# A change to a kernel

A Trainium2 kernel in raw Bass. Each change is traced through the code before it is run; then its result is given, and at the end why.

## The inputs

From the reference program:

~~~python
D_MODEL = 1024
BATCH = 1
SEQ = 256
DEPTH = 1
SC_WIDTH = D_MODEL // 4
SC_GROUPS = 4
SC_KERNEL = 3
SB_HEAD_DIM = 64
SB_HEADS = (D_MODEL // 4) // SB_HEAD_DIM
SB_WIDTH = SB_HEADS * SB_HEAD_DIM
SB_BLOCK = 128
SSM_INNER = D_MODEL // 2
SSM_HEAD_DIM = 64
SSM_HEADS = SSM_INNER // SSM_HEAD_DIM
SSM_GROUPS = 2
SSM_STATE = 64
SSM_CONV = 4
SSM_CHUNK = 256
SSM_CONV_DIM = SSM_INNER + 2 * SSM_GROUPS * SSM_STATE
N_BRANCH = 3
FFN_HIDDEN = -(-8 * D_MODEL // (3 * 256)) * 256
NORM_EPS = 1e-6
N_MOD = 6
PROJ_SIZES = (SC_WIDTH, SC_WIDTH, SC_WIDTH,
              SB_WIDTH, SB_WIDTH, SB_WIDTH,
              SSM_INNER, SSM_CONV_DIM, SSM_HEADS,
              D_MODEL, D_MODEL, D_MODEL)
IN_PROJ = sum(PROJ_SIZES)
MIX_WIDTH = D_MODEL
ATTN_WIDTH = MIX_WIDTH // 2
POOL_WIDTH = MIX_WIDTH - ATTN_WIDTH
N_HEADS = 8
HEAD_DIM = ATTN_WIDTH // N_HEADS
DILATED_BRANCHES = ((128, 1), (512, 4), (2048, 16))
MAX_SPAN = 2048
Q_BLOCK = 128
POOL_WINDOWS = (2, 4, 8, 16)
def setup_inputs(seed=0):
    out = dict(first_inputs(seed))
    for name, value in second_inputs(seed + 1).items():
        if name != "x":
            out[name + "_2"] = value
    return out
def setup_inputs(seed=0):
    import zlib
    import numpy as np
    out = dict(_drawn_inputs(seed))
    spreads = {}
    factors = {'ssm_conv_b': 8.0,
     'ssm_d': 6.394,
     'ssm_norm_w': 4.662,
     'b_ada_2': 5.412,
     'norm1_g_2': 5.341,
     'pool_scale_2': 3.599,
     'norm2_g_2': 3.697}
    for name, (base, spread) in spreads.items():
        noise = np.random.default_rng([zlib.crc32(name.encode()), seed]).standard_normal(out[name].shape)
        drawn = base * np.exp(spread * noise) if base else spread * noise
        out[name] = __import__('jax').numpy.asarray(drawn.astype(out[name].dtype))
    for name, factor in factors.items():
        out[name] = (out[name] * factor).astype(out[name].dtype)
    return out
~~~

## The kernel

This version passes the check below. Parts that the changes do not touch are left out, as marked.

~~~python
from collections import deque
from contextlib import ExitStack
import numpy as np
import concourse.bass as bass
from concourse import mybir
ALU = mybir.AluOpType
ACT = mybir.ActivationFunctionType
F32 = mybir.dt.float32
F32R = mybir.dt.float32r
U32 = mybir.dt.uint32
X = mybir.AxisListType.X
P = 128
D = 1024
# ... lines 14 to 18 left out
FB = 22
PAIRS = FB // 2
# ... lines 21 to 65 left out
for _name, _n in (("c", 8), ("c2", 8), ("mod_b", 96), ("g_pre_mix", 8), ("g_pre_ffn", 8), ("g_post_mix", 8),
                  ("g_post_ffn", 8), ("norm1", 8), ("norm2", 8), ("ssm_b", 6), ("ssm_w", 24), ("sc_w", 6),
                  ("ssm_norm", 4), ("pool_scale", 4), ("ssm_d", 4), ("dt_b", 8), ("a_log", 8),
                  ("ident", P), ("tri", P), ("ones", P), ("suffix", P), ("w_dt", 64),
# ... lines 70 to 75 left out
def build(nc, stream, mod_w, small, x, band, final_g, experts, out):
    with ExitStack() as ctx:
# ... lines 78 to 107 left out
        diag = sb("diag", D)
# ... lines 109 to 116 left out
        ps = ctx.enter_context(nc.psum_tensor("ps", [P, 8, 512], F32))
        BM, BX = 2, 7
# ... lines 119 to 125 left out
        def c_(name, a=0, b=None):
            lo, hi = SMALL[name]
            return sm[:, lo + a:(hi if b is None else lo + b)]
# ... lines 129 to 141 left out
        def early_bank(j):
            return (BM, BX, BM, BM)[j]
# ... lines 144 to 183 left out
        diag2 = mod_sum[:, 4 * T:4 * T + D]
# ... lines 185 to 192 left out
        final_row = diag[:, :]
# ... lines 194 to 216 left out
        gated, x_half, x_sq, x_mean, x_root = sem("gated"), sem("x_half"), sem("x_sq"), sem("x_mean"), sem("x_root")
# ... lines 218 to 220 left out
        diag_ready, row_mm, row_ready = sem("diag_ready"), sem("row_mm"), sem("row_ready")
# ... lines 222 to 234 left out
        silu_done, hid_ready, hid_step = sem("silu_done"), sem("hid_ready"), sem("hid_step")
# ... lines 236 to 324 left out
        @block.tensor
        def _(pe):
            mm = nc.tensor.matmul
            def arrived(kind, j):
                u = AT[kind, j]
                if kind == "wq":
                    pe.wait_ge(query_in[j], 16)
                    return query_w[j]
                if (kind, j) == ("wo2", 2):
                    pe.wait_ge(wo2_in, 16)
                    return spare[:, :]
                pe.wait_ge(w_in[u % RING], 16 * (u // RING + 1))
                return slot[u % RING]
            def mod_sum_over_partitions(m, columns=None):
                for b in range(2):
                    if m < MOD_EARLY and not columns:
                        at = 8 * (m % 2) + 2 * (m // 2) + b
                        o = ps[:, early_bank(m // 2), at:at + 1]
                    else:
                        o = columns[b] if columns else ps[:, BM, 2 * m + b:2 * m + b + 1]
                    at = T * sum_place(m) + b * P
                    last = mm(o, mod_sum[:, at:at + P], c_("ones", 0, 1),
                              start=True, stop=True)
                last.then_inc(mod_used, 1)
            def mod_units(*ms):
                for m in ms:
                    pe.wait_ge(mod_summed, m + 1)
                    if m in MOD_READS:
                        pe.wait_ge(mod_read, MOD_EARLY // 2 + MOD_READS.index(m))
                    elif m in (4, 6):
                        pe.wait_ge(mod_read, (1, 3)[m // 2 - 2])
                    mod_sum_over_partitions(m)
            def gemm_T(w, bank, rhs, new=None):
                for b in range(2):
                    for k in range(KC):
                        if new is not None and b == 0:
                            hT_chunk(new, k)
                        at = (b * KC + k) * P
                        last = mm(ps[:, bank, b * T:(b + 1) * T], w[:, at:at + P], rhs[:, k, :],
                                  start=(k == 0), stop=(k == KC - 1))
                return last
            def parts(kind, j):
                u = AT[kind, j]
                pe.wait_ge(lo_dve, u - SPLIT0 + 1)
                pe.wait_ge(lo_pool, u - SPLIT0 + 1)
                return w_hi[u % RING], w_lo[u % RING]
            def mm3(o, lhs, rhs, start, stop, **kw):
                mm(o, lhs[1], rhs[0], start=start, stop=False, **kw)
                mm(o, lhs[0], rhs[1], start=False, stop=False, **kw)
                return mm(o, lhs[0], rhs[0], start=False, stop=stop, **kw)
            hT_parts = (hT_h, hT_l)
            def gemm3_T(w, bank):
                for b in range(2):
                    for k in range(KC):
                        at = (b * KC + k) * P
                        last = mm3(ps[:, bank, b * T:(b + 1) * T], [v[:, at:at + P] for v in w],
                                   [v[:, k, :] for v in hT_parts], k == 0, k == KC - 1)
                return last
            evacs = [0]
            def bank_free():
                n = evacs[0]
                evacs[0] += 1
                if n >= 2:
                    pe.wait_ge(evac, n - 1)
                return n % 2
            def proj_T(kind, j):
                w = arrived(kind, j)
                gemm_T(w, bank_free(), hT).then_inc(unit_done, 1)
            def transposes(n):
                for t in range(NT):
                    pe.wait_ge(xn_ready, NT * n + t + 1)
                    for k in range(KC):
                        last = nc.tensor.transpose(ps[:, B3 + k // 2, (k % 2) * T + t * P:(k % 2) * T + (t + 1) * P],
                                                   xn[:, t, k * P:(k + 1) * P], c_("ident"))
                        if t == NT - 1 and k % 2:
                            last.then_inc(x_T, 1)
            def hT_chunk(n, k):
                if n == 0:
                    pe.wait_ge(hT_act, k + 1)
                elif k >= 4:
# ... lines 405 to 415 stand in the diff
                    broadcast_half(n, h)
            def wide(kind, j, lhs):
                w = arrived(kind, j)
                bank = B3 + 2 * (j // 2)
                for t in range(NT):
                    for k in range(4):
                        kk = 4 * (j % 2) + k
                        last = mm(ps[:, bank + t, :], lhs[:, kk, t * P:(t + 1) * P], w[:, 512 * k:512 * k + 512],
                                  start=(kk == 0), stop=(kk == KC - 1))
                last.then_inc(unit_done, 1)
            pe.wait_ge(small_in, 16)
            mod_units(0, 1)
            transposes(0)
            def xbc_part(j, *ks):
                w = arrived("xbc", j)
                for b in range(2):
                    for k in ks:
                        pe.wait_ge(hT_act, k + 1)
                        at = (b * KC + k) * P
                        last = mm(ps[:, (0, 1, BX)[j], b * T:(b + 1) * T], w[:, at:at + P], hT[:, k, :],
                                  start=(k == 0 and b == 0), stop=(k == KC - 1), skip_group_check=True)
                if KC - 1 in ks:
                    last.then_inc(unit_done, 1)
            xbc_part(0, 0, 1)
            mod_units(2, 3)
            xbc_part(0, 2, 3)
            mod_units(4, 5)
            xbc_part(1, 0, 1, 2, 3)
            xbc_part(0, 4, 5)
            xbc_part(1, 4, 5)
            mod_units(6, 7)
            pe.wait_ge(mod_read, 2)
            xbc_part(2, 0, 1)
            xbc_part(0, 6, 7)
            xbc_part(1, 6, 7)
            xbc_part(2, 2, 3, 4, 5, 6, 7)
            evacs[0] = 3
            proj_T("sc", 0)
            pe.wait_ge(evac, 3)
            for t in range(NT):
                for k in range(KC):
                    last = mm(ps[:, BX, 8 * t:8 * t + 8], hT[:, k, t * P:(t + 1) * P],
                              c_("w_dt", 8 * k, 8 * k + 8), start=(k == 0), stop=(k == KC - 1))
            last.then_inc(dt_mm, 1)
            for j in range(1, 3):
                proj_T("sc", j)
            for j in range(2):
                proj_T("qk", j)
            w = arrived("v", 0)
            bank = bank_free()
            for t in range(NT):
                for k in range(KC):
                    last = mm(ps[:, bank, t * T:(t + 1) * T], hT[:, k, t * P:(t + 1) * P], w[:, k * T:(k + 1) * T],
                              start=(k == 0), stop=(k == KC - 1))
            last.then_inc(unit_done, 1)
            def sb_scores(h, part, stop):
                r = slice(64 * (h % 2), 64 * (h % 2) + 64)
                q, k = qk[r, h // 2, :], qk[r, 2 + h // 2, :]
                if part == 0:
                    return mm(ps[:, B3 + h, 0:T], k[:, 0:P], q[:, :], start=True, stop=stop)
                return mm(ps[:, B3 + h, T:T + P], k[:, P:T], q[:, P:T], start=True, stop=stop)
            pe.wait_ge(evac, 8)
            for h in range(4):
                sb_scores(h, 0, True)
                last = sb_scores(h, 1, True)
            last.then_inc(sb_z, 1)
            for j in range(2):
                proj_T("z", j)
            for j in range(12):
                proj_T("gl", j)
                if j == 3:
                    mod_units(*range(8, 12))
                if j == 2:
                    pe.wait_ge(sb_lk, 1)
                    for h in range(4):
                        sb_scores(h, 0, False)
                        mm(ps[:, B3 + h, P:T], c_("ones"), sbl[:, h, T:T + P], start=False, stop=False)
                        mm(ps[:, B3 + h, 0:T], c_("suffix"), sbl[:, h, 0:T], start=False, stop=True)
                        sb_scores(h, 1, False)
                        last = mm(ps[:, B3 + h, T:T + P], c_("suffix"), sbl[:, h, T:T + P], start=False, stop=True)
                    last.then_inc(sb_sum, 1)
                if j == 4:
                    for t in range(NT):
# ... lines 499 to 501 left out
                        for b in range(4):
                            last = nc.tensor.transpose(ps[:, BX, b * P:(b + 1) * P], xbc[:, b, t * P:(t + 1) * P],
                                                       c_("ident"))
                        last.then_inc(xs_T, 1)
                if j == 5:
                    pe.wait_ge(a_ready, 1)
                    pe.wait_ge(x_tok_ready, NT)
                    acs = ps[:, BX, 0:16]
                    mm(acs[:, 0:8], c_("tri"), dtb[:, 16:24], start=True, stop=True)
                    mm(acs[:, 8:16], c_("ones"), dtb[:, 16:24], start=True, stop=False)
                    mm(acs[:, 8:16], c_("tri"), dtb[:, 24:32], start=False, stop=True).then_inc(acs_col_mm, 1)
                if j == 6:
# ... lines 514 to 516 left out
                    for h in range(4):
                        r = slice(64 * (h % 2), 64 * (h % 2) + 64)
                        o = ps[r, BX, (h // 2) * T:(h // 2) * T + T]
# ... lines 520 to 549 left out
                if j == 9:
                    pe.wait_ge(ysq_ready, 1)
                    pe.wait_ge(sb_y, 1)
                    for g in range(2):
                        for b in range(2):
                            last = mm(ps[:, BX, g * T:(g + 1) * T], c_("ones"), ysq[:, 2 * g + b, :], start=(b == 0),
                                      stop=(b == 1))
                    last.then_inc(ysum_mm, 1)
            mod_units(*range(16, 20))
            pe.wait_ge(ya_ready, 1)
            pe.wait_ge(yc_ready, 1)
            for j in range(4):
                if j == 1:
                    pe.wait_ge(yms, 1)
                    pe.wait_ge(evac, 23)
                if j >= 2:
                    pe.wait_ge(merged, j - 1)
                w = arrived("br", j)
                banks = (3, 4, 5) if j % 2 == 0 else (6, 7, 0)
                at = 0
                for n, (y, kc) in enumerate(((ya, 2), (yb, 2), (yc, 4))):
                    for b in range(2):
                        for k in range(kc):
                            last = mm(ps[:, banks[n], b * T:(b + 1) * T], w[:, at:at + P], y[:, k, :],
                                      start=(k == 0), stop=(k == kc - 1))
                            at += P
                last.then_inc(unit_done, 1)
            pe.wait_ge(merged, 4)
            for j in range(2):
                wide("wo", j, mT)
                broadcast_half(0, j)
            wo_rest = [arrived("wo", j) for j in (2, 3)]
            for t in range(NT):
                for j in range(2):
                    for k in range(4):
                        kk = 4 * j + k
                        last = mm(ps[:, B3 + 2 + t, :], mT[:, kk, t * P:(t + 1) * P],
                                  wo_rest[j][:, 512 * k:512 * k + 512], start=(kk == 0), stop=(kk == KC - 1))
                    if t == 1:
                        last.then_inc(unit_done, 1)
                if t == 0:
                    last.then_inc(y_tile, 1)
            def tile_transposes(n, t):
                pe.wait_ge(xn_ready, NT * n + t + 1)
                for k in range(KC):
                    last = nc.tensor.transpose(ps[:, B3 + t + 2 * (k // 4), (k % 4) * P:(k % 4 + 1) * P],
                                               xn[:, t, k * P:(k + 1) * P], c_("ident"))
                    if t == 1 and k % 4 == 3:
                        last.then_inc(x_T, 2)
            tile_transposes(1, 0)
            mod_units(*range(20, 24))
            tile_transposes(1, 1)
            def gate_up(j, bank):
                gemm3_T(parts("gu", j), bank).then_inc(unit_done, 1)
            def down(w, first, final):
                for a in range(2):
                    for b in range(2):
                        f, t = (b, a) if final else (a, b)
                        for n in range(2):
                            cols_f = slice(f * D + 512 * n, f * D + 512 * n + 512)
                            last = mm3(ps[:, B3 + 2 * n + t, :],
                                       [v[:, f, t * P:(t + 1) * P] for v in (hid_h, hid_l)],
                                       [v[:, cols_f] for v in w], first and f == 0, final and f == 1,
                                       skip_group_check=True)
                    if final and a == 0:
                        last.then_inc(y_tile, 1)
                last.then_inc(unit_done, 1)
            def first_two(kind, new):
                both = (parts(kind, 0), parts(kind, 1))
                for k in (0, 4, 1, 5, 2, 6, 3, 7):
                    hT_chunk(new, k)
                    for j, w in enumerate(both):
                        for b in range(2):
                            at = (b * KC + k) * P
                            last = mm3(ps[:, j, b * T:(b + 1) * T], [v[:, at:at + P] for v in w],
                                       [v[:, k, :] for v in hT_parts], k == 0 and b == 0, k == KC - 1,
                                       skip_group_check=True)
                        if k == KC - 1:
                            last.then_inc(unit_done, 1)
            first_two("gu", 1)
            pe.wait_ge(hid_ready, 1)
            gate_up(2, 0)
            mod_units(*range(24, MOD_FRONT))
            pe.wait_ge(hid_ready, 2)
# ... lines 634 to 640 stand in the diff
                    pe.wait_ge(lo_dve, 3 * i + (u0 - SPLIT0 + 1 - 6))
                    pe.wait_ge(lo_pool, 3 * i + (u0 - SPLIT0 + 1 - 6))
                    return w_hi[u0 % RING], w_lo[u0 % RING]
                w = parts_of(0)
                pe.wait_ge(hid_ready, 2 * i - 1)
                gemm3_T(w, 0).then_inc(unit_done, 1)
                for n in range(2):
                    pe.wait_ge(mod_summed, 2 * i + (27 + n))
                    mod_sum_over_partitions(n, [ps[:, BM, bass.ds(4 * i + (52 + 2 * n + b), 1)] for b in range(2)])
                w = parts_of(1)
# ... lines 651 to 662 stand in the diff
                pe.wait_ge(evac, 23 + j - 1)
                gemm3_T(w, j % 2).then_inc(unit_done, 1)
            def token_part(kind, j, t, bank):
                w = parts(kind, j)
                for k in range(4):
                    kk = 4 * j + k
                    last = mm3(ps[:, bank, :], [v[:, kk, t * P:(t + 1) * P] for v in hT_parts],
                               [v[:, 512 * k:512 * k + 512] for v in w], kk == 0, kk == KC - 1)
                return last
            def att_scores(b):
                pe.wait_ge(evac, 27)
                if b:
                    pe.wait_ge(at_read, b)
                for n in range(4):
                    h = 4 * b + n
                    r = slice(64 * (h % 2), 64 * (h % 2) + 64)
                    q, k = qk2[r, h // 2, :], qk2[r, 4 + h // 2, :]
                    mm(ps[:, B3 + n, 0:P], q[:, 0:P], k[:, 0:P], start=True, stop=True)
                    last = mm(ps[:, B3 + n, P:384], q[:, P:T], k[:, :], start=True, stop=True)
                last.then_inc(at_s, 1)
            flat = ps[:, :, :].rearrange("p b n -> p (b n)")
            def att_transposes(b):
                pe.wait_ge(at_p, b + 1)
                if b == 0:
                    pe.wait_ge(at_read, 2)
                else:
                    pe.wait_ge(pool_y, 1)
                    pe.wait_ge(evac, 30)
                for n in range(4):
                    for m in range(3):
                        at = 2048 * (1 - b) + 384 * n + P * m
                        last = nc.tensor.transpose(flat[:, at:at + P], pnrm[b][:, n, P * m:P * m + P], c_("ident"))
                last.then_inc(at_T, 1)
            def att_values(b):
                pe.wait_ge(at_pT, b + 1)
                if b:
                    pe.wait_ge(at_o, b)
                else:
                    pe.wait_ge(evac, 31)
                for n in range(4):
                    h = 4 * b + n
                    r = slice(64 * (h % 2), 64 * (h % 2) + 64)
                    o = ps[r, BX, (n // 2) * T:(n // 2) * T + T]
                    mm(o, v2[:, 0, 64 * h:64 * h + 64], pT[:, n, 0:T], start=True, stop=True)
                    last = mm(o[:, P:T], v2[:, 1, 64 * h:64 * h + 64], pT[:, n, T:384], start=False, stop=True,
                              skip_group_check=True)
                last.then_inc(at_pv, 1)
            pe.wait_ge(evac, 26)
            token_part("u2", 0, 0, 0)
            att_scores(0)
            token_part("u2", 0, 1, 1).then_inc(unit_done, 1)
            token_part("u2", 1, 0, 0)
            token_part("u2", 1, 1, 1).then_inc(unit_done, 1)
            broadcast_half(2, 0)
            att_scores(1)
            broadcast_half(2, 1)
            pe.wait_ge(mod_read, MOD_EARLY // 2 + 3)
            token_part("v2", 0, 0, BM)
            pe.wait_ge(band_in, 16)
            pe.wait_ge(evac, 29)
            for g in range(4):
                o = ps[:, g // 2, (g % 2) * T:(g % 2) * T + T]
                mm(o, u2[:, 0, g * P:(g + 1) * P], band_sb[:, 0, g, :], start=True, stop=True)
                last = mm(o[:, P:T], u2[:, 1, g * P:(g + 1) * P], band_sb[:, 1, g, P:T], start=False, stop=True,
                          skip_group_check=True)
            last.then_inc(pool_mm, 1)
            pe.wait_ge(row_ready, 6)
            token_part("v2", 0, 1, BX).then_inc(unit_done, 1)
            att_transposes(0)
            pe.wait_ge(pool_ev, 1)
            for g in range(4):
                last = mm(ps[:, g // 2, (g % 2) * T:(g % 2) * T + T], c_("pool_w", g * P, (g + 1) * P),
                          pooled[:, g, :], start=True, stop=True)
            last.then_inc(pool_out, 1)
            token_part("v2", 1, 0, BM)
            token_part("v2", 1, 1, BX).then_inc(unit_done, 1)
            def wo2_part(j, t, ks=range(4)):
                w = arrived("wo2", j)
                lhs = pool_T if j % 2 else mT
                for k in ks:
# ... lines 743 to 789 left out
            broadcast_half(3, 0)
            wo2_part(2, 1).then_inc(unit_done, 1)
            broadcast_half(3, 1)
            broadcast_half(4, 0)
            broadcast_half(4, 1)
# ... lines 795 to 799 left out
            def sub_scores(h):
                pe.wait_ge(evac, 31 + h + 1)
                if h in (1, 3):
                    pe.wait_ge(row_ready, 10 if h == 1 else 12)
                if h >= 2:
                    pe.wait_ge(s_ready, h - 1)
                for t in range(NT):
                    for p in range(2):
                        last = mm(ps[:, (BM, BX)[h % 2], (2 * t + p) * P:(2 * t + p + 1) * P],
# ... lines 809 to 815 left out
                gemm_T(w, h % 2, hT).then_inc(unit_done, 1)
            def expert_sums(n0, n1):
                for n in range(n0, n1):
                    t = n // TOPK % NT
                    pe.wait_ge(spread_ready, n + 1)
                    first, final = n in (0, TOPK), n >= EXPERTS_EACH - 2 * TOPK and n % TOPK == TOPK - 1
                    for b in range(2):
                        last = mm(ps[:, B3 + 2 * t + b, :], spread_w[n // FEW % 2][:, n % FEW, :],
                                  row[ROW_OF[n]][:, D + 512 * b:D + 512 * b + 512], start=first, stop=final)
                        if n == EXPERTS_EACH - 1:
                            last.then_inc(y_done, 1)
                    if n < EXPERTS_EACH - 1:
                        last.then_inc(row_used, 1)
            done = 0
            for h in range(1, HEADS):
                n = ROWS_BEFORE_QUERY[h]
                expert_sums(done, n)
                head_query(h)
                done = n + 4
                if h == 3:
                    pe.wait_ge(s_ready, 2)
                    broadcast_half(5, 0)
                    expert_sums(n, n + 3)
                    broadcast_half(5, 1)
                    expert_sums(n + 3, n + 6)
                    done = n + 6
                else:
                    expert_sums(n, done)
                sub_scores(h)
            expert_sums(done, EXPERTS_EACH)
        @block.scalar
        def _(act):
            step = Steps(act, act_step)
            A = nc.scalar.activation
            def squares(n, source, outs):
                for m, (s, o) in enumerate(zip(source, outs)):
                    A(o, s, ACT.Square, accum_out=stat[:, 8 * (n % 4) + m:8 * (n % 4) + m + 1]).then_inc(sq_sum, 1)
            def y_square(n, t, b):
                at = 16 * n - 8 + 2 * t + b
                A(spare[:, 1024 * t + 512 * b:1024 * t + 512 * b + 512], ps[:, B3 + 2 * b + t, :], ACT.Square,
                  accum_out=stat[:, at:at + 1]).then_inc(y_sq, 1)
            def y_square_root(n, t):
                act.wait_ge(y_mean, NT * (n - 1) + t + 1)
                A(stat[:, 30 + 4 * n + t:31 + 4 * n + t], stat[:, 46 + 4 * n + t:47 + 4 * n + t], ACT.Sqrt)\
                    .then_inc(y_root, 1)
            def x_squares(n, t):
                for b in range(2):
                    act.wait_ge(x_half, 4 * (n - 1) + 2 * t + b + 1)
                    at = 16 * n - 4 + 2 * t + b
                    A(cut(areaA, 6144 + 1024 * t + 512 * b, 512), x_sb[:, t, 512 * b:512 * b + 512], ACT.Square,
                      accum_out=stat[:, at:at + 1]).then_inc(x_sq, 1)
            def x_square_root(n, t):
                act.wait_ge(x_mean, NT * (n - 1) + t + 1)
                A(stat[:, 32 + 4 * n + t:33 + 4 * n + t], stat[:, 48 + 4 * n + t:49 + 4 * n + t], ACT.Sqrt)\
                    .then_inc(x_root, 1)
            def square_root(n, w):
                act.wait_ge(mean_sq, n + 1)
                A(stat[:, 32 + 2 * (n % 8):32 + 2 * (n % 8) + w], stat[:, 48 + 2 * (n % 8):48 + 2 * (n % 8) + w],
                  ACT.Sqrt).then_inc(root, 1)
            def hT_part(n):
                for k in range(KC if n == 0 else 4):
                    act.wait_ge(x_T, KC // 2 * n + (k // 2 + 1 if n == 0 else 2 * (k // 4) + 2))
                    src = transposed(n, k)
                    act.wait_ge(col_ready, 2 * (k // 2) + 2 if n == 0 else (8, 10, 11, 15)[n])
                    scale, bias = (cols[:, c + k:c + k + 1] for c in (16 * n, 16 * n + 8))
                    A(by_tile(hT[:, k, :]), src, ACT.Identity, scale=scale, bias=bias).then_inc(hT_act, 1)
                    if n in (1, 2):
                        A(by_tile(hT_h[:, k, :]), src, ACT.Identity, scale=scale, bias=bias).then_inc(hTh_act, 1)
            def hT_tile(t):
                act.wait_ge(col_ready, 15)
                for k in range(KC):
                    act.wait_ge(x_T, KC // 2 * (3 + t) + 2 * (k // 4) + 2)
                    A(hT[:, k, t * P:(t + 1) * P], ps[:, B3 + t + 2 * (k // 4), (k % 4) * P:(k % 4 + 1) * P],
                      ACT.Identity, scale=cols[:, 48 + k:49 + k], bias=cols[:, 56 + k:57 + k]).then_inc(hT_act, 1)
            def copy_out(kind, j, dst, func=ACT.Identity, scale=1.0, bank=0, w=512):
                act.wait_ge(unit_done, DONE(kind, j))
                src = ps[:, bank, :].rearrange("p (b t) -> p b t", b=2)
                A(dst, src, func, scale=scale).then_inc(evac, 1)
            def split_hi(u, i=0):
                act.wait_ge(w_in[u % RING], i * 16 + 16 * (u // RING + 1))
# ... lines 896 to 904 stand in the diff
            gate_halves = [gate_row[:, 0:512], gate_row[:, 512:1024]]
            act.wait_ge(c_in, 16)
            A(cols[:, 48:64], c_("c", 0, 16), ACT.Silu).then_inc(c_silu, 1)
            act.wait_ge(x_in, 16)
            squares(0, [x_sb[:, t, :] for t in range(NT)], [xn[:, t, :] for t in range(NT)])
            square_root(0, 2)
            act.wait_ge(small_in, 16)
            A(dtb[:, 32:40], c_("a_log"), ACT.Exp).then_inc(a_exp, 1)
            hT_part(0)
            n = 0
            for j in range(3):
                copy_out("xbc", j, xbc_raw[:, 2 * j:2 * j + 2, 3:], bank=(0, 1, BX)[j])
                n += 1
            for j in range(3):
                copy_out("sc", j, sc[:, 2 * j:2 * j + 2, :], bank=n % 2)
                n += 1
            act.wait_ge(dt_lin, 2)
            A(dtb[:, 64:80], dtb[:, 48:64], ACT.Exp, scale=-1.0).then_inc(dt_exp, 1)
            act.wait_ge(dt_one, 1)
            A(dtb[:, 96:112], dtb[:, 80:96], ACT.Ln).then_inc(dt_log, 1)
            for j in range(2):
                copy_out("qk", j, qk[:, 2 * j:2 * j + 2, :], scale=(0.125 if j == 0 else 1.0), bank=n % 2)
                n += 1
            copy_out("v", 0, v1, bank=n % 2)
            n += 1
            z4 = ps[:, B3:B3 + 4, 0:384]
            act.wait_ge(sb_z, 1)
            step(A(sbl, z4, ACT.Abs))
            step.wait()
            step(A(sbl, sbl, ACT.Exp, scale=-1.0))
            step.wait()
            A(sbl, sbl, ACT.Ln, bias=1.0).then_inc(sb_log, 1)
            for b in range(6):
                act.wait_ge(conv_done, b + 1)
                A(xbc[:, b, :], xbc[:, b, :], ACT.Silu, bias=c_("ssm_b", b, b + 1)).then_inc(xbc_ready, 1)
            for j in range(2):
                copy_out("z", j, zg[:, 2 * j:2 * j + 2, :], func=ACT.Silu, bank=n % 2)
                n += 1
            for j in range(12):
                copy_out("gl", j, gates[:, 2 * j:2 * j + 2, :], func=ACT.Sigmoid, bank=n % 2)
                n += 1
                if j == 4:
                    act.wait_ge(sb_arg, 1)
                    A(sba, sba, ACT.Exp).then_inc(sb_att, 1)
                    for t in range(NT):
                        act.wait_ge(xs_T, t + 1)
                        A(x_tok[:, t, :], ps[:, BX, :], ACT.Identity).then_inc(x_tok_ready, 1)
                if j == 6:
                    act.wait_ge(sb_out, 1)
                    A(yb, ps[:, BX, :].rearrange("p (b t) -> p b t", b=2), ACT.Identity).then_inc(sb_y, 1)
                if j == 6:
                    for hh in range(2):
                        act.wait_ge(dec_arg, 8 * hh + 8)
                        A(decay[:, 4 * hh:4 * hh + 4, :], decay[:, 4 * hh:4 * hh + 4, :], ACT.Exp)\
                            .then_inc(dec_exp, 1)
                if j == 9:
                    act.wait_ge(yms, 1)
                    A(ysq[:, 0:2, :], ysq[:, 0:2, :], ACT.Sqrt).then_inc(yroot, 1)
            row_copy(0, gate_halves)
            act.wait_ge(merged, 4)
            split_hi(SPLIT0)
            A(stat[:, 46:47], c_("ones", 0, 1), ACT.Sqrt)
            act.wait_ge(unit_done, DONE("wo", 1))
            y_square(1, 0, 0)
            y_square(1, 1, 0)
            act.wait_ge(y_tile, 1)
            y_square(1, 0, 1)
            y_square_root(1, 0)
            x_squares(1, 0)
            x_square_root(1, 0)
            act.wait_ge(unit_done, DONE("wo", 3))
            y_square(1, 1, 1)
            y_square_root(1, 1)
            x_squares(1, 1)
            x_square_root(1, 1)
            split_hi(SPLIT0 + 1)
            hT_part(1)
            split_hi(SPLIT0 + 2)
            for f in range(2):
# ... lines 984 to 991 stand in the diff
                    act.wait_ge(hid_ready, 2 * i + (f - 1))
                    A(sg[:, f, :], ps[:, f, 0:T], ACT.Silu).then_inc(silu_done, 1)
                    if f == 0:
                        split_hi(SPLIT0 + 5 - 3, i)
# ... lines 996 to 1002 stand in the diff
                y_square(2, 0, b)
            y_square_root(2, 0)
            act.wait_ge(unit_done, DONE("dn", PAIRS - 1))
            for b in range(2):
                y_square(2, 1, b)
            y_square_root(2, 1)
            x_squares(2, 0)
            x_squares(2, 1)
            x_square_root(2, 0)
            x_square_root(2, 1)
            split_hi(AT["qk2", 2])
            hT_part(2)
            for j in range(4):
                copy_out("qk2", j, qk2[:, 2 * j:2 * j + 2, :], bank=j % 2)
                split_hi(AT["qk2", 3] + j)
            split_hi(AT["v2", 1])
            def token_major(kind, dst, banks):
                act.wait_ge(unit_done, DONE(kind, 1))
                for t in range(NT):
                    A(dst[:, t, :], ps[:, banks[t], :], ACT.Identity).then_inc(evac, 1)
            def att_exp(b):
                act.wait_ge(at_max, b + 1)
                for n in range(4):
                    for t, (lo, hi) in enumerate(((0, P), (P, 384))):
                        A(pnrm[b][:, n, lo:hi], pexp[:, n, lo:hi], ACT.Exp, scale=0.125,
                          bias=stat[:, 4 * t + n:4 * t + n + 1]).then_inc(at_exp, 1)
            def pT_copy(b):
                act.wait_ge(at_T, b + 1)
                if b:
                    act.wait_ge(at_pv, b)
                at = 2048 * (1 - b)
                A(pT, flat_ps[:, at:at + 1536].rearrange("p (a b) -> p a b", a=4), ACT.Identity).then_inc(at_pT, 1)
            def o_copy(b):
                act.wait_ge(at_pv, b + 1)
                A(mT[:, 2 * b:2 * b + 2, :], ps[:, BX, :].rearrange("p (b t) -> p b t", b=2), ACT.Identity)\
                    .then_inc(at_o, 1)
            flat_ps = ps[:, :, :].rearrange("p b n -> p (b n)")
            att_exp(0)
            token_major("u2", u2, (0, 1))
            act.wait_ge(gated, 8)
            row_copy(2, gate_halves)
            att_exp(1)
            act.wait_ge(pool_mm, 1)
            A(pooled, flat_ps[:, 0:1024].rearrange("p (a b) -> p a b", a=4), ACT.Identity).then_inc(pool_ev, 1)
            pT_copy(0)
            act.wait_ge(pool_out, 1)
            for g in range(4):
                A(pool_T[:, g, :], flat_ps[:, g * T:(g + 1) * T], ACT.Identity,
                  scale=c_("pool_scale", g, g + 1)).then_inc(act_step if g < 3 else pool_y, 1)
            step.n += 3
            token_major("v2", v2, (BM, BX))
            o_copy(0)
            pT_copy(1)
            o_copy(1)
            A(stat[:, 46:47], c_("ones", 0, 1), ACT.Sqrt)
            def residual_root(t):
                act.wait_ge(res_done, 1 + t)
                A(xn[:, t, :], x_sb[:, t, :], ACT.Square, accum_out=stat[:, 8 + t:9 + t]).then_inc(sq_sum, 1)
                act.wait_ge(mean_sq, 2 + t)
                A(stat[:, 42 + t:43 + t], stat[:, 58 + t:59 + t], ACT.Sqrt).then_inc(root, 1)
            residual_root(0)
            hT_tile(0)
            act.wait_ge(q_first_mm, 1)
            A(cut(qh[:, 0, :], 0, 2, T)[:, :, 0:P], cut(ps[:, 0, :], 0, 2, T)[:, :, 0:P], ACT.Identity)\
                .then_inc(q_first, 1)
            act.wait_ge(s_first_mm, 1)
            A(score[0][:, 0:T], ps[:, BM, 0:T], ACT.Identity).then_inc(s_first, 1)
            row_copy(3, scale_row)
            row_copy(4, shift_row)
            def score_copy(h):
                act.wait_ge(s_mm, h + 1)
                if h >= 4:
                    act.wait_ge(idx_ready, 2 * h - 5)
                A(score[h], ps[:, (BM, BX)[h % 2], :], ACT.Identity).then_inc(s_ready, 1)
            def head_copy(h):
                act.wait_ge(unit_done, DONE("wq", h))
                if h >= 2:
                    act.wait_ge(s_mm, h - 1)
                A(qh[:, h % 2, :], ps[:, h % 2, :], ACT.Identity).then_inc(evac, 1)
            def gate_exp(n):
# ... lines 1083 to 1085 left out
            def weigh(n):
# ... lines 1087 to 1093 left out
                step(A(weight, weight, ACT.Identity, scale=gate_h[h % 2][:, t, n % TOPK:n % TOPK + 1]))
# ... lines 1095 to 1097 left out
                A(spread_w[n // FEW % 2][:, n % FEW, :], c_("ident"), ACT.Identity, scale=weight)\
# ... lines 1099 to 1104 left out
            A(cut(qh[:, 0, :], 0, 2, T)[:, :, P:T], cut(ps[:, 0, :], 0, 2, T)[:, :, P:T], ACT.Identity).then_inc(evac, 1)
            act.wait_ge(s_mm, 1)
            A(score[0][:, T:2 * T], ps[:, BM, T:2 * T], ACT.Identity).then_inc(s_ready, 1)
            for n in range(EXPERTS_EACH):
                if n:
                    weigh(n)
                for h in range(1, HEADS):
                    first = ROWS_BEFORE_QUERY[h]
                    if n == first + 2:
                        head_copy(h)
                        if h == 3:
                            half_copy(5, 0, gate_halves[0])
                    if h == 3 and n == first + 5:
                        half_copy(5, 1, gate_halves[1])
# ... lines 1119 to 1129 left out
            A(stat[:, 46:47], c_("ones", 0, 1), ACT.Sqrt)
# ... lines 1131 to 1137 left out
            A(xn[:, 1, 512:], y_tmp[:, 0:512], ACT.Identity, scale=stat[:, 45:46]).then_inc(last_out, 1)
# ... lines 1139 to 1211 left out
        def _(dve):
# ... lines 1213 to 1234 left out
            def gate_y(n, t, b):
                half = slice(512 * b, 512 * b + 512)
                dve.wait_ge(y_sq, 4 * (n - 1) + (2 * t + b if n == 2 else 2 * b + t) + 1)
                V.tensor_tensor(xn[:, t, half], ps[:, B3 + 2 * b + t, :], gate_row[:, half], ALU.mult).then_inc(gated, 1)
            def add_y(n, t):
# ... lines 1240 to 1243 left out
                dve.wait_ge(gated, 4 * (n - 1) + (2 + 2 * t if n == 2 else 3 + t))
                for b in range(2):
                    half = slice(512 * b, 512 * b + 512)
                    V.scalar_tensor_tensor(out=x_sb[:, t, half], in0=xn[:, t, half], scalar=r, in1=x_sb[:, t, half],
# ... lines 1248 to 1336 left out
            diag3 = diag[:, :].rearrange("p (k n) -> p k n", k=8)
            def spread(n, vec):
# ... lines 1339 to 1342 left out
                V.tensor_tensor(diag2.rearrange("p (k n) -> p k n", k=8) if n == 4 else diag3, ident8,
# ... lines 1344 to 1373 left out
            step(V.tensor_tensor(lin.rearrange("p (t h) -> p t h", t=NT),
                                 ps[:, BX, 0:16].rearrange("p (t h) -> p t h", t=NT),
# ... lines 1376 to 1433 left out
            V.tensor_copy(dtb[:, 176:192], ps[:, BX, 0:16]).then_inc(acs_read, 1)
# ... lines 1435 to 1463 left out
            V.tensor_scalar(ysq[:, 0:2, :], ps[:, BX, :].rearrange("p (b t) -> p b t", b=2), 1.0 / (2 * P), EPS, ALU.mult,
# ... lines 1465 to 1498 left out
            dve.wait_ge(row_ready, 2)
# ... lines 1500 to 1504 left out
            def hidden(f, i=0):
# ... lines 1506 to 1510 left out
                V.tensor_tensor(hid_l[:, f, :], hid[:, f, :], hid_h[:, f, :].bitcast(F32), ALU.subtract)\
                    .then_inc(hid_ready, 1)
# ... lines 1513 to 1547 left out
            dve.wait_ge(row_ready, 4)
# ... lines 1549 to 1603 left out
            def last_attention_residual(t):
                if t == 0:
                    dve.wait_ge(row_ready, 6)
# ... lines 1607 to 1752 left out
            def with_rows(t, n, rows, op):
                dve.wait_ge(row_ready, 2 * n + 2)
                dve.wait_ge(x_T, KC // 2 * (4 + t))
                for b in range(2):
                    half = xn[:, t, 512 * b:512 * b + 512]
                    step(V.tensor_tensor(half, half, rows[b], op))
# ... lines 1759 to 1763 left out
            def last_residual(t, b):
                half = slice(512 * b, 512 * b + 512)
                step(V.tensor_tensor(y_tmp[:, half], ps[:, B3 + 2 * t + b, :], gate_row[:, half], ALU.mult))
                step.wait()
                ins = V.tensor_tensor(x_sb[:, t, half], x_sb[:, t, half], y_tmp[:, half], ALU.add)
# ... lines 1769 to 1791 left out
            for n in range(8, EXPERTS_EACH):
# ... lines 1793 to 1798 left out
                if n == EXPERTS_EACH - 12:
                    dve.wait_ge(row_ready, 12)
# ... lines 1801 to 1852 left out
def _constants():
# ... lines 1854 to 1867 left out
    return {
        "ident": p == c, "tri": p <= c, "ones": np.ones((P, P)), "suffix": p >= c,
# ... lines 1870 to 1873 left out
def kernel(**inputs):
# ... lines 1875 to 1886 left out
    hidden = FB * P
    gu = f["w_ffn_in"].reshape(KC, P, 2, FB, P).transpose(3, 1, 2, 0, 4).reshape(FB, P, UNIT)
# ... lines 1889 to 1936 left out
~~~

## The check

Each version is built for the chip and then run in the instruction-level simulator with its race detector on. The run must end, and the outputs must be finite and agree with the reference within bounds. A version can fail by a data race, a semaphore race, a deadlock, NaN or inf, wrong values, a read of memory that it has not written, or a refusal by the build. The simulator fills memory that was never written with NaN and refuses most reads of bytes that still belong to an earlier tile.

## Change 1, to the kernel above

~~~diff
--- before.py
+++ after.py
@@ -405,11 +405,11 @@
                     pe.wait_ge(hT_dve, 4 * (n - 1) + k - 3)
                 else:
                     pe.wait_ge(hT_lo, 4 * (n - 1) + k + 1)
-            def broadcast_half(n, h):
+            def broadcast_half(n, h, bank=BX):
                 pe.wait_ge(diag_ready, n + 1)
-                if 2 * n + h > 0:
+                if bank == BX and 2 * n + h > 0:
                     pe.wait_ge(row_ready, 2 * n + h)
-                mm(ps[:, BX, :], c_("ones"), (diag2 if n == 4 else diag)[:, 512 * h:512 * h + 512], start=True, stop=True)\
+                mm(ps[:, bank, :], c_("ones"), (diag2 if n == 4 else diag)[:, 512 * h:512 * h + 512], start=True, stop=True)\
                     .then_inc(row_mm, 1)
             def broadcast_row(n):
                 for h in range(2):
@@ -634,7 +634,6 @@
             down(parts("dn", 0), True, False)
             mod_units(MOD_FRONT, MOD_FRONT + 1)
             gate_up(3, 1)
-            broadcast_half(1, 0)
             with pe.Fori(2, PAIRS) as i:
                 def parts_of(n):
                     u0 = AT["gu", 4] + n
@@ -651,12 +650,14 @@
                 pe.wait_ge(hid_ready, 2 * i)
                 down(w, False, False)
                 gemm3_T(parts_of(2), 1).then_inc(unit_done, 1)
-            broadcast_half(1, 1)
+            broadcast_half(1, 0)
+            broadcast_half(1, 1, 0)
             pe.wait_ge(hid_ready, FB)
             down(parts("dn", PAIRS - 1), False, True)
             tile_transposes(2, 0)
             tile_transposes(2, 1)
             evacs[0] = 24
+            pe.wait_ge(row_ready, 4)
             first_two("qk2", 2)
             for j in range(2, 4):
                 w = parts("qk2", j)
@@ -896,9 +897,9 @@
                 if u >= SPLIT0 + RING:
                     act.wait_ge(unit_done, i * RING + (u - RING + 1))
                 A(w_hi[u % RING], slot[u % RING], ACT.Identity).then_inc(hi_ready, 1)
-            def half_copy(n, h, half):
+            def half_copy(n, h, half, bank=BX):
                 act.wait_ge(row_mm, 2 * n + h + 1)
-                A(half, ps[:, BX, :], ACT.Identity).then_inc(row_ready, 1)
+                A(half, ps[:, bank, :], ACT.Identity).then_inc(row_ready, 1)
             def row_copy(n, halves):
                 for h in range(2):
                     half_copy(n, h, halves[h])
@@ -984,8 +985,6 @@
                 act.wait_ge(unit_done, DONE("gu", f))
                 A(sg[:, f, :], ps[:, f, 0:T], ACT.Silu).then_inc(silu_done, 1)
                 split_hi(SPLIT0 + 3 + f)
-            act.wait_ge(gated, 4)
-            half_copy(1, 0, gate_halves[0])
             with act.Fori(1, PAIRS) as i:
                 for f in range(2):
                     act.wait_ge(unit_done, 3 * i + (AT["gu", 2 + f] - 3 + 1))
@@ -996,7 +995,9 @@
                         split_hi(SPLIT0 + 6 - 3, i)
                     else:
                         split_hi(SPLIT0 + 7 - 3, i)
-            half_copy(1, 1, gate_halves[1])
+            act.wait_ge(gated, 4)
+            half_copy(1, 0, gate_halves[0])
+            half_copy(1, 1, gate_halves[1], 0)
             A(stat[:, 46:47], c_("ones", 0, 1), ACT.Sqrt)
             act.wait_ge(y_tile, 2)
             for b in range(2):
~~~

### Trace

1. The diff, hunk by hunk.
- PE `broadcast_half` gains `bank=BX`. With another bank it skips the `row_ready` wait.
- PE: `broadcast_half(1, 0)` leaves its place before `pe.Fori(2, PAIRS)`.
- PE after the loop: `broadcast_half(1, 0)` in bank 7, then `broadcast_half(1, 1, 0)` in bank 0, ahead of `pe.wait_ge(hid_ready, FB)`. A new `pe.wait_ge(row_ready, 4)` stands before `first_two("qk2", 2)`.
- ACT `half_copy` gains `bank=BX`.
- ACT: `act.wait_ge(gated, 4)` and `half_copy(1, 0, ...)` leave their place before `act.Fori(1, PAIRS)`.
- ACT after the loop: the `gated` wait, then both copies, the second from bank 0.

2. Counts of `row_mm` and `row_ready`. Row 0 raises each to 2. `broadcast_half(1, 0)` raises `row_mm` to 3 and `broadcast_half(1, 1, 0)` raises it to 4. ACT waits `2 * n + h + 1`, which is 3 and then 4, and raises `row_ready` to 3 and 4. PE increments in order and ACT consumes in order. DVE's `dve.wait_ge(row_ready, 4)` is still met with both halves copied. The counts agree.

3. Can the moved bank 7 half collide? It waits `row_ready >= 2`, so ACT has copied row 0 out of bank 7. Its next printed writer is `broadcast_half(2, 0)`, which waits `row_ready >= 4`. In the loop PE writes banks 0, 1, `BM` = 2 and the `down` banks at B3. Bank 7 is safe.

4. Is `gate_row` overwritten too early? The copies write both its halves. `act.wait_ge(gated, 4)` still precedes them, and four `gated` increments mean that all four `gate_y(1, t, b)` multiplies have read the row. The same increments existed earlier in the program, so the wait is met. This closes.

5. Does the default keep the other callers intact? Rows 0, 2, 3, 4 and 5 call without `bank`, so `bank == BX` holds and the old wait `2 * n + h` stays. Operand legality: a matmul of 512 fp32 columns fills exactly bank 0, and ScalarE may read it. Both are legal.

6. Who owns bank 0 when `broadcast_half(1, 1, 0)` is issued? Before the loop `first_two("gu", 1)` fills banks 0 and 1 with units 0 and 1. `gate_up(2, 0)` follows `hid_ready >= 1`, and `gate_up(3, 1)` follows `hid_ready >= 2`. So `hid_ready` reaching f + 1 is what says that hidden f has finished with bank f % 2.
- First trip, i = 2: wait `hid_ready >= 3`, `gemm3_T(w, 0)` writes gu 4 in bank 0; wait `hid_ready >= 4`, `down`, `gemm3_T(parts_of(2), 1)` writes gu 5 in bank 1.
- Middle trip, i = 6: wait 11, gu 12 in bank 0; wait 12, gu 13 in bank 1.
- Last trip, i = 10, since PAIRS = 11: wait 19, gu 20 in bank 0; wait 20, gu 21 in bank 1.

So at loop exit bank 0 holds gu 20, whose consumption is announced by `hid_ready` 21. PE has waited only for 20.

7. What does PE wait for between the loop and the bank 0 write? `broadcast_half(1, 0)` waits `diag_ready >= 2` and `row_ready >= 2`. The second call waits `diag_ready >= 2` alone, because `bank == BX` is false. Neither concerns gu 20. The wait `pe.wait_ge(hid_ready, FB)`, for 22, stands one line below the write and cannot hold it back.

8. Who reads bank 0 for gu 20? ACT on trip i = 10, f = 0 runs `A(sg[:, f, :], ps[:, f, 0:T], ACT.Silu)` after `unit_done` for gu 20. DVE's `hidden(0, i)` then finishes with `hid_ready` 21; its read of the other half of the bank is in left-out lines. The printed Silu is enough: the broadcast's `start=True` matmul overwrites all 512 columns, columns 0 to 255 included.

9. Could another wait order that Silu before the write? `parts_of(2)` at i = 10 waits for `lo_dve` and `lo_pool` on the gu 21 unit. Taking gu 4 as unit offset 5, in line with the constants `- 6` and the three units per trip, the count wanted is 32, for offset 31. ACT's `split_hi(SPLIT0 + 7 - 3, i)` supplies offset 4 + 3i, which is 31 at i = 9. That is issued before ACT's trip 10, so the high part needed for gu 21 precedes the Silu of gu 20. The low-part loops on DVE and Pool are left out; no printed line puts offset 31 after hidden 20. The `mod_summed` wait, 2i + 28 = 48 at most, comes before gu 21 and counts column sums, not bank 0 reads.

10. Does distance in time help? `down` and `gemm3_T` lie between gu 20 and the broadcast on PE, so the Silu may usually have finished. Yet the only relation is elapsed time. The Trainium skill's PSUM page states that a TensorE write and a ScalarE or VectorE access on one bank and quadrant at once raise `PSUM_COLLISION`, and that the bank must be guarded by a semaphore. No semaphore guards it here.

11. The later side of bank 0. The new `pe.wait_ge(row_ready, 4)` precedes `first_two("qk2", 2)`, so the copy of bank 0 has finished before qk2 overwrites it. ACT's copy waits `row_mm >= 4`. That end is ordered.

12. Deadlock: ACT waits for `row_mm` 3 and 4 only after its loop, and PE's broadcasts need nothing from ACT's post-loop code. DVE's `row_ready` 4 wait comes after `hidden`. PE then obtains `hid_ready` 22 without the copies. No cycle appears.

13. Weighing: the counts, bank 7, the `gate_row` reuse and the qk2 end close. The bank 0 broadcast is unordered with ACT's Silu of gu 20 and with hidden 20, since `hid_ready` 21 is not awaited first. The forecast is a data race in PSUM bank 0, reported by the race detector even where the timing happens to give right values. The residual chance of passing lies in left-out DVE or Pool order.

Verdict before the run: it fails with a data race (chance of passing: 9 in 100).

### Result

The version failed with a data race.

~~~text
PsumBankConflict: PSUM bank conflict (core 0): PE WRITE(ps) and the earlier Activation READ(ps) both use PSUM bank 0, partitions 0-31, and nothing orders them: the earlier instruction is Activation instruction #130 and engine PE is only synchronized with Activation instructions through #129.
Prior Instruction I-3164 : ACT Activation wait:S[hid_ready]>=R[Activation_tmp_3161] out=[dt.float32@areaA_set:[[8216, 128], [1, 256]]] in=[dt.float32@ps_set:[[4096, 128], [1, 256]], 0, 1, 0] func=ActivationFunctionType.Silu  update:S[silu_done]++1
Current Instruction I-1434 :  PE Matmult wait:S[diag_ready]>=2 out=[dt.float32@ps_set:[[4096, 128], [1, 512]]] in=[dt.float32@diag_set+512:[[1024, 128], [1, 512]], dt.float32@small_set+480:[[3504, 128], [1, 128]]] start_tensor_calc=True stop_tensor_calc=True tile_size=(128, 128) tile_position=(0, 0)  update:S[row_mm]++1
~~~

## Trying a fix

Step 6 found this fault. The message's PE WRITE with `row_mm` is `broadcast_half(1, 1, 0)`; its Activation READ with `silu_done` is the Silu of gu 20, instruction #130, while PE is synchronized only through #129. PE must first await `hid_ready` 21, which is `FB - 1`.

~~~diff
--- before.py
+++ after.py
@@ -652,4 +652,5 @@
                 gemm3_T(parts_of(2), 1).then_inc(unit_done, 1)
             broadcast_half(1, 0)
+            pe.wait_ge(hid_ready, FB - 1)
             broadcast_half(1, 1, 0)
             pe.wait_ge(hid_ready, FB)
~~~

`hid_ready` 21 comes from hidden 20, which follows the Silu and the reads of bank 0, so the write is ordered after them. Gu 21 uses bank 1, and the old wait for `FB` still guards `down`. Hidden 20 needs neither broadcast, so no deadlock should arise, and no count changes. The remaining risk is a second fault around `row_mm`, `diag` or `gate_row` in left-out lines; it looks small. Chance of passing: 90 in 100.

The patched version passed the check.

The run confirms that `pe.wait_ge(hid_ready, FB - 1)` cures the bank 0 fault, and that no deadlock or second fault stops the check; the patched version was not run on a chip. Both moved halves stay. Given up is a start of the second broadcast before hidden 20 ends. That hidden 20 follows the Silu, ends its own reads of bank 0 before `hid_ready` 21 and needs neither broadcast rests partly on left-out lines. By the same count, placing the broadcast after the wait for `FB` would also do (not run).

## Why change 1 failed

A TensorE write and a ScalarE read of one PSUM bank and quadrant must be ordered by a semaphore. The rule comes from the message and from the Trainium skill's PSUM page. Before the change both halves went to `BX`, each behind its `row_ready` wait, so bank 0 was not touched here. A chip would be harmed on an overlapping schedule (not run).

The trace in hindsight. Steps 6 to 8 decided it, and the run bears them out. Recounted, 19 and 20 for trip 10, 32 and 31 in step 9, and 48 for `mod_summed` hold. Steps 8, 9 and 12 lean on left-out DVE and Pool lines. The message settles step 9's doubt: nothing there ordered the Silu first. The patched version's pass supports step 11 and the absence of a deadlock in step 12.

To carry over. When a matmul is redirected to a PSUM bank that other work has used, count which semaphore value releases the bank's last tenant and check that the engine has awaited that value, or something ordered after it, before the new write and not on the line after.
